# A change to a kernel

A Trainium2 kernel in raw Bass. Each change is traced through the code before it is run; then its result is given, and at the end why.

## The inputs

From the reference program:

~~~python
D_MODEL = 1024
BATCH = 1
SEQ = 256
DEPTH = 2
CHUNK = 64
N_A_LAYERS = DEPTH // 2
N_B_LAYERS = DEPTH - N_A_LAYERS
HEAD_DIM = 64
MIX_WIDTH = D_MODEL
MEM_HEADS = 4
MEM_WIDTH = MEM_HEADS * HEAD_DIM
MIXER_WIDTH = MIX_WIDTH - MEM_WIDTH
POOL_WINDOWS = (2, 4, 8, 16)
POOL_GROUPS = len(POOL_WINDOWS)
POOL_GROUP_WIDTH = MIXER_WIDTH // POOL_GROUPS
ATTN_HEADS = MIXER_WIDTH // HEAD_DIM
KV_HEADS = 4
GQA_GROUP = ATTN_HEADS // KV_HEADS
WINDOW = 128
WINDOW_CHUNKS = WINDOW // CHUNK
ROT_DIM = HEAD_DIM // 4
ROPE_THETA = 500000.0
D_FF = ((8 * D_MODEL // 3 + 127) // 128) * 128
N_MEM = 256
EPS = 1e-6
NEG_INF = -1e30
kernel_name = 'hybrid_pool_swa_sink_yoco_encoder'
_drawn_inputs = setup_inputs
def setup_inputs(seed: int = 0) -> dict:
    key = jax.random.key(seed)
    ks = jax.random.split(key, 26)
    def nrm(k, shape, fan_in):
        return jax.random.normal(k, shape, jnp.float32) * (fan_in ** -0.5)
    def gain(k, shape):
        return 1.0 + 0.05 * jax.random.normal(k, shape, jnp.float32)
    start = jax.random.randint(ks[2], (BATCH, 1), 0, 4096, dtype=jnp.int32) * CHUNK
    positions = (start + jnp.arange(SEQ, dtype=jnp.int32)[None, :]).astype(jnp.int32)
    return {
        'x': jax.random.normal(ks[0], (BATCH, SEQ, D_MODEL), jnp.float32),
        'mem': jax.random.normal(ks[1], (BATCH, N_MEM, D_MODEL), jnp.float32),
        'positions': positions,
        'ffn1_norm': gain(ks[3], (DEPTH, D_MODEL)),
        'ffn1_w_gate_up': nrm(ks[4], (DEPTH, D_MODEL, 2 * D_FF), D_MODEL),
        'ffn1_w_down': nrm(ks[5], (DEPTH, D_FF, D_MODEL), D_FF),
        'mix_norm': gain(ks[6], (DEPTH, D_MODEL)),
        'w_in': nrm(ks[7], (DEPTH, D_MODEL, MIX_WIDTH), D_MODEL),
        'w_out': nrm(ks[8], (DEPTH, MIX_WIDTH, D_MODEL), MIX_WIDTH),
        'pool_w': nrm(ks[9], (N_A_LAYERS, POOL_GROUPS, POOL_GROUP_WIDTH, POOL_GROUP_WIDTH), POOL_GROUP_WIDTH),
        'pool_scale': gain(ks[10], (N_A_LAYERS, MIXER_WIDTH)),
        'attn_q_norm': gain(ks[11], (N_B_LAYERS, HEAD_DIM)),
        'attn_sinks': 0.5 * jax.random.normal(ks[12], (N_B_LAYERS, ATTN_HEADS), jnp.float32),
        'kv_norm': gain(ks[13], (D_MODEL,)),
        'w_kv': nrm(ks[14], (D_MODEL, 2 * KV_HEADS * HEAD_DIM), D_MODEL),
        'k_norm': gain(ks[15], (HEAD_DIM,)),
        'mem_norm': gain(ks[16], (DEPTH, D_MODEL)),
        'w_mem_kv': nrm(ks[17], (DEPTH, D_MODEL, 2 * MEM_WIDTH), D_MODEL),
        'mem_q_norm': gain(ks[18], (DEPTH, HEAD_DIM)),
        'mem_k_norm': gain(ks[19], (DEPTH, HEAD_DIM)),
        'ffn2_norm': gain(ks[20], (DEPTH, D_MODEL)),
        'ffn2_w_gate_up': nrm(ks[21], (DEPTH, D_MODEL, 2 * D_FF), D_MODEL),
        'ffn2_w_down': nrm(ks[22], (DEPTH, D_FF, D_MODEL), D_FF),
    }
def setup_inputs(seed=0):
    import zlib
    import numpy as np
    out = dict(_drawn_inputs(seed))
    spreads = {}
    factors = {'attn_q_norm': 8.0,
     'attn_sinks': 8.0,
     'kv_norm': 7.912,
     'k_norm': 8.0,
     'mem_norm': 8.0,
     'mem_q_norm': 8.0,
     'mem_k_norm': 8.0}
    for name, (base, spread) in spreads.items():
        noise = np.random.default_rng([zlib.crc32(name.encode()), seed]).standard_normal(out[name].shape)
        drawn = base * np.exp(spread * noise) if base else spread * noise
        out[name] = __import__('jax').numpy.asarray(drawn.astype(out[name].dtype))
    for name, factor in factors.items():
        out[name] = (out[name] * factor).astype(out[name].dtype)
    return out
~~~

## The kernel

This version passes the check below. Parts that the changes do not touch are left out, as marked.

~~~python
from contextlib import ExitStack
import numpy as np
import concourse.bass as bass
from concourse import mybir
F32 = mybir.dt.float32
F32R = mybir.dt.float32r
I32 = mybir.dt.int32
ALU = mybir.AluOpType
ACT = mybir.ActivationFunctionType
AX = mybir.AxisListType
P = 128
D = 1024
S = 256
NT = S // P
KC = D // P
# ... lines 16 to 18 left out
HD = 64
MIXER = 768
NHA = MIXER // HD
KVH = 4
GQA = NHA // KVH
MEMH = 4
GROUPS = 4
GW = MIXER // GROUPS
GC = GW // 2
WINDOWS = (2, 4, 8, 16)
CHUNK = 64
# ... lines 30 to 34 left out
SLOTS = 3
WARM_PRODUCTS = (6, 4)
MAGIC = 1.5 * 2.0 ** 23
SUM_BANK = 0
GU_BANK = 4
TR_BANK = 6
FIRST_BANKS = ((SUM_BANK, SUM_BANK + 1), (SUM_BANK + 2, SUM_BANK + 3))
RS_BANK = SUM_BANK + 1
KV_BANK = GU_BANK + 2
def two_pi_parts():
    a = np.floor(2 * np.pi * 2 ** 9) / 2 ** 9
    b = np.floor((2 * np.pi - a) * 2 ** 22) / 2 ** 22
    return float(a), float(b), float(2 * np.pi - a - b)
STAGES = [("ffn0", 0), ("mkv0", 2), ("z0b", 2), ("z0a", 2), ("out0", 4), ("ffn1", 0), ("kv", 2),
          ("ffn2", 0), ("z1a", 2), ("mkv1", 2), ("z1b", 2), ("out1", 4), ("ffn3", 0)]
COLUMN_HALF = {"mkv0": 0, "mkv1": 0, "kv": 0, "z0a": 0, "z0b": 1, "z1a": 0, "z1b": 1}
def weight_slots():
    used = [0] * SLOTS
    base = 0
    units = {}
    for name, n in STAGES:
        if n == 0:
# ... lines 57 to 60 left out
            units[name, "gate"] = [(a, used[a]), (b, used[b])]
            units[name, "down"] = (c, used[c])
            units[name, "end"] = (a, used[a] + STEPS)
            units[name, 0], units[name, 1] = units[name, "gate"]
# ... lines 65 to 68 left out
        else:
            for m in range(n):
                x = (base + m) % SLOTS
                units[name, m] = (x, used[x])
                used[x] += 1
            base += n
    return units
UNIT = weight_slots()
# ... lines 77 to 79 left out
def column_units(name, n):
    return (UNIT[name, n], UNIT[name, 2 + n]) if name.startswith("out") else (UNIT[name, 0], UNIT[name, 1])
# ... lines 82 to 98 left out
QUERY_BANK = (6, 7, 1, 3)
ROUNDS = [("mem", 0, 0, MEMH, 2 * P), ("mem", 1, 0, MEMH, 2 * P),
          ("band", 0, 0, 8, P), ("band", 1, 0, 8, P), ("band", 0, 8, 4, P), ("mem", 0, 0, MEMH, 2 * P),
          ("band", 1, 8, 4, P), ("mem", 1, 0, MEMH, 2 * P)]
LAYER_ROUNDS = [(0, 2), (2, 8)]
TURNED_ROUNDS = 4
ACT_COPIED = 2
Z_ORDER = [(0, 1), (0, 0), (1, 0), (1, 1)]
# ... lines 107 to 122 stand in the diff
    t = np.arange(S)
    band = np.zeros((S, GROUPS, S), np.float32)
    for g, w in enumerate(WINDOWS):
        count = np.where(t < EARLY, np.minimum(t + 1, w), 1)
        share = np.where(t < EARLY, 1.0, 1.0 / w)
        inside = (t[:, None] <= t[None, :]) & (t[:, None] > t[None, :] - w)
# ... lines 129 to 134 stand in the diff
        "c_ident": ident,
        "c_band0": np.ascontiguousarray(band[0:P]),
        "c_band1": np.ascontiguousarray(band[P:S, :, P:S]),
        "c_early": np.ascontiguousarray(early[list(POOL_PLACES)].transpose(1, 0, 2).astype(np.float32)),
        "c_inv_freq": inv_freq,
    }
def encoder_kernel(nc, a, out):
    with ExitStack() as ctx:
# ... lines 143 to 146 left out
        ps = ctx.enter_context(nc.psum_tensor("ps", [P, 8, 512], F32))
        w_raw = [sb(f"w_raw{s}", [P, 4, 512]) for s in range(SLOTS)]
        w_hi = [sb(f"w_hi{s}", [P, 4, 512], F32R) for s in range(SLOTS)]
        w_lo = [sb(f"w_lo{s}", [P, 4, 512], F32R) for s in range(SLOTS)]
# ... lines 151 to 153 left out
        mem_blocks = z[:, :, :].rearrange("p t d -> p (t d)").rearrange("p (k t) -> p k t", t=S)
        key_blocks = ycat[:, 0, 0:NT * KVH * HD].rearrange("p (t c) -> p t c", t=NT)
        key_rows = ycat[:, 1, :].rearrange("p (n t) -> p n t", n=KVH)
        both = sb("mainT", [P, KC, 2, S], F32R)
        tr_hi = {n: sb(f"{n}T_hi", [P, KC, S], F32R) for n in ("side", "y")}
        tr_lo = {n: sb(f"{n}T_lo", [P, KC, S], F32R) for n in ("side", "y")}
        tr_hi["main"], tr_lo["main"] = both[:, :, 0, :], both[:, :, 1, :]
        zp_hi, zp_lo = (x["y"][:, :, :].rearrange("p k t -> p (k t)")[:, 0:NT * MIXER].rearrange("p (t d) -> p t d", t=NT)
                        for x in (tr_hi, tr_lo))
        gate_up_f = sb("gate_up_f", [P, 2, 2, S])
# ... lines 164 to 172 left out
        mem_turned = [x[:, :, :].rearrange("p t n -> p (t n)").rearrange("p (k t) -> p k t", t=S) for x in (kv_sb, mkv_sb)]
        kT = sb("kT", [P, KVH, S])
        mkT = sb("mkT", [P, MEMH // 2, S])
        mqT = sb("mqT", [P, MEMH // 2, S])
# ... lines 177 to 179 left out
        pool_w = shared[:, 1536:1536 + POOL_CHUNKS * GW].rearrange("p (k d) -> p k d", d=GW)
        pool_scale = shared[:, 3072:3072 + POOL_CHUNKS]
        qT = shared[:, 0:8 * S].rearrange("p (n t) -> p n t", n=8)
        probs = sb("probs", [P, 2, SOFT])
        pT = sb("pT", [P, 2, SOFT])
        gain_rows = [pT[0:FIRST_GAINS * KC, 0, 0:P], pT[0:(GAINS - FIRST_GAINS) * KC, 0, P:2 * P]]
        squares = probs[:, 1, :]
        rs_rows = pT[:, 1, 0:S]
        pooled_first = kv_sb[:, :, :].rearrange("p t n -> p (t n)").rearrange("p (k t) -> p k t", t=S)
        pooled_last = kT[:, 0:2, :]
        pooledT = {k: pooled_first[:, i, :] if i < 4 else pooled_last[:, i - 4, :] for i, k in enumerate(POOL_PLACES)}
# ... lines 191 to 226 left out
        first_landed = [sem(f"first_landed{k}") for k in range(KC)]
# ... lines 228 to 236 left out
        lo_ready = [sem(f"lo_ready{s}") for s in range(SLOTS)]
# ... lines 238 to 279 left out
        pooled_done = sem("pooled_done")
        pooled_ready = sem("pooled_ready")
        pool_y_done = sem("pool_y_done")
# ... lines 283 to 344 left out
        def head_view(name):
            src = {"mk": mkv_sb[:, :, 0:MEMH * HD], "k": kv_sb[:, :, 0:KVH * HD], "mq": z[:, :, MIXER:D]}[name[:-1]]
# ... lines 347 to 366 left out
        def scale_view(r):
# ... lines 368 to 372 left out
            first = 8 * t + (4 if kind == "mem" else 0)
# ... lines 374 to 393 left out
        def pool_out(k):
            return ps[:, POOL_OUT_BANK[k], 0:S]
# ... lines 396 to 402 left out
        def _(sp):
# ... lines 404 to 410 left out
            def load(unit, b, parts, turn=0):
                s, c = unit
                if not isinstance(turn, int) or c + turn > 0:
                    sp.wait_ge(lo_ready[s], (c + turn) * 2 + (b - 1))
                for dst, src in parts:
                    sp.dma_start(dst, src).then_inc(raw_landed[s][b], 16)
# ... lines 417 to 423 left out
            def load_down(name, i, unit=None, halves=(0, 1)):
                turn = i if unit is None else 0
# ... lines 426 to 461 left out
            for k in range(4, KC):
                load_first(k)
            for name, n in STAGES:
                if n == 0:
# ... lines 466 to 472 left out
                    load_down(name, STEPS - 1, UNIT[name, "end"])
# ... lines 474 to 484 left out
            for e in range(2):
                sp.wait_ge(h_ready[1][1], 6 + e)
                cols = slice(512 + e * 256, 512 + (e + 1) * 256)
# ... lines 488 to 490 left out
        def _(pool):
            step = [0]
            def link(ins):
                step[0] += 1
                ins.then_inc(pool_step, 1)
                pool.wait_ge(pool_step, step[0])
            def row_roots(name):
                for t in range(NT):
                    c = SUMS.index(name) * NT + t
                    pool.wait_ge(row_summed, c + 1)
                    link(nc.gpsimd.tensor_scalar(row_ms[:, c:c + 1], row_ss[:, c:c + 1], 1.0 / D, EPS, ALU.mult, ALU.add))
                    nc.gpsimd.tensor_tensor(row_rs[:, c:c + 1], row_ms[:, c:c + 1], minus_half[:, 0:1],
                                            ALU.pow).then_inc(row_scaled, 1)
            def head_roots(entry):
                name, t = (entry, None) if isinstance(entry, str) else entry
                x = HEADNORMS.index(name)
                cols = slice(0, 8) if t is None else slice(8 * t, 8 * t + 8)
                pool.wait_ge(head_summed, head_no(entry))
                share, eps = (1.0, EPS * HD) if "q" in name else (1.0 / HD, EPS)
                link(nc.gpsimd.tensor_scalar(head_ms[:, x, cols], head_ss[:, x, cols], share, eps, ALU.mult, ALU.add))
                nc.gpsimd.tensor_tensor(head_rs[:, x, cols], head_ms[:, x, cols], minus_half[:, 0:8],
                                        ALU.pow).then_inc(head_scaled, 1)
            nc.gpsimd.memset(warm[:, :], 0.0).then_inc(warm_ready, 1)
            link(nc.gpsimd.memset(minus_half[:, :], -0.5))
            nc.gpsimd.memset(table_scratch[:, :], 0.0).then_inc(ones_ready, 1)
            nc.gpsimd.memset(head_gain_col[0:ROT, 2:3], 1.0).then_inc(ones_ready, 1)
            nc.gpsimd.memset(head_gain_col[0:ROT, 4:5], 1.0).then_inc(ones_ready, 1)
            pool.wait_ge(ones_ready, 3)
# ... lines 519 to 524 stand in the diff
                (pos_i[:, 1:2], a["positions"][0, P:S].rearrange("(p o) -> p o", o=1)),
# ... lines 526 to 532 stand in the diff
                (head_gain_col[HD:P, 0:1], a["mem_k_norm"][0].rearrange("(p o) -> p o", o=1)),
                (head_gain_col[0:HD, 1:2], a["mem_q_norm"][0].rearrange("(p o) -> p o", o=1)),
                (head_gain_col[HD:P, 1:2], a["mem_q_norm"][0].rearrange("(p o) -> p o", o=1)),
                (head_gain_col[ROT:HD, 2:3], a["k_norm"][ROT:HD].rearrange("(p o) -> p o", o=1)),
                (head_gain_col[HD + ROT:P, 2:3], a["k_norm"][ROT:HD].rearrange("(p o) -> p o", o=1)),
                (head_gain_col[0:HD, 3:4], a["mem_k_norm"][1].rearrange("(p o) -> p o", o=1)),
# ... lines 539 to 545 left out
                (sinks[:, :], a["attn_sinks"][0].partition_broadcast(P)),
            ]
            for name, first, n in GAIN_ROWS[1:]:
                src = a[name].rearrange("l (k p) -> (l k) p", p=P) if n == 2 else a[name].rearrange("(k p) -> k p", p=P)
                row = (first - FIRST_GAINS) * KC
                pool.dma_start(gain_rows[1][row:row + n * KC, :], src).then_inc(gains_landed[1], 16)
            row_roots("H0")
            assert len(small) == SMALL_LOADS
            mem_tokens = a["mem"][0].rearrange("(i f) c -> f i c", f=BLOCK)
            for e in range(SMALL_LOADS // 4):
                pool.wait_ge(gu_done, 3 + e)
                for dst, src in small[4 * e:4 * e + 4]:
                    pool.dma_start(dst, src).then_inc(consts_landed, 16)
                if e < KC // 2:
                    for k in (2 * e, 2 * e + 1):
                        for q in range(BLOCKS):
                            cols = slice(k * P + q * BLOCK, k * P + (q + 1) * BLOCK)
                            pool.dma_start(mem_blocks[q * BLOCK:(q + 1) * BLOCK, k, :].rearrange("f (i c) -> f i c", c=BLOCK),
                                           mem_tokens[:, :, cols]).then_inc(mem_blocks_landed, 16)
# ... lines 565 to 567 left out
            pool.wait_ge(consts_landed, 16 * SMALL_LOADS)
# ... lines 569 to 575 left out
            pool.wait_ge(head_ready, HEADREADY.index("k1") + 1)
            for i in range(BLOCKS):
                for j in range(BLOCKS):
                    src = key_blocks[i * BLOCK:(i + 1) * BLOCK, :, :].rearrange("p t (n c) -> p n t c", n=KVH)
                    dst = key_rows[j * BLOCK:(j + 1) * BLOCK, :, :].rearrange("p n (t c) -> p n t c", t=NT)
                    c = j % 2 * BLOCK
                    for n in range(KVH):
                        pool.dma_start(dst[:, n, :, i * BLOCK:(i + 1) * BLOCK],
                                       src[:, n, :, c:c + BLOCK]).then_inc(keys_landed, 16)
# ... lines 585 to 592 left out
        def _(act):
            def high(stage, unit, j, halves=(0, 1), turn=0):
                s, c = unit
                landings = 32 if s == UNIT["ffn0", 1][0] else 0
                for b in halves:
                    act.wait_ge(raw_landed[s][b], (c + turn) * 32 + landings)
                    if not isinstance(turn, int) or c + turn > 0:
                        act.wait_ge(weights_used[s], (c + turn) * 2 + (b - 1))
                    if stage not in WEIGHT_GAIN:
                        ins = nc.scalar.copy(half(w_hi[s], b), half(w_raw[s], b))
                    else:
                        for kk in (2 * b, 2 * b + 1):
                            g = WEIGHT_GAIN[stage] * KC + 4 * j + kk
                            ins = nc.scalar.activation(w_hi[s][:, kk, :], w_raw[s][:, kk, :], ACT.Copy,
                                                       scale=gain_col[:, g:g + 1])
                    ins.then_inc(hi_ready[s], 1)
            def high_first(k):
                s, _ = FIRST_UNIT[k // 4]
                act.wait_ge(first_landed[k], 16)
                nc.scalar.copy(w_hi[s][:, k % 4, :], w_raw[s][:, k % 4, :]).then_inc(hi_ready[s] if k % 2 else first_hi, 1)
# ... lines 613 to 620 left out
            def high_unit(name, m, halves=(0, 1)):
                high(name, UNIT[name, m], unit_part(name, m)[1], halves)
            def row_sum(name, t):
                src = ycat if name == "M" else h
# ... lines 625 to 638 left out
            def split(name, t, b):
                if name in SCALES:
                    act.wait_ge(scaled[t][b], scale_no(name, t, b))
                    src = scaled_view(t, b)
                elif name == "M":
                    act.wait_ge(mem_blocks_turned, b + 1)
                    src = turned_view(name, t, b)
                elif (name, b) == ("Y1", 0):
                    act.wait_ge(o_done, 2 * (LAYER_ROUNDS[1][0] + t + 1))
                    src = turned_view(name, t, b)
                else:
                    act.wait_ge(turned[t][b], turn_no(name, b))
                    src = turned_view(name, t, b)
                nc.scalar.copy(tr_hi[SPLIT_INTO.get(name, "main")][:, 4 * b:4 * b + 4, t * P:(t + 1) * P],
                               src).then_inc(split_hi[t][b], 1)
            def parts(f, c, fb):
# ... lines 655 to 663 left out
                nc.scalar.copy(gate_up_f[:, :, fb, :],
                               ps[:, GU_BANK + 2 * fb:GU_BANK + 2 * fb + 2, S:2 * S]).then_inc(parts_copied, 1)
# ... lines 666 to 668 left out
            def scale_rows(f):
                act.wait_ge(rs_turned, f + 1)
                nc.scalar.copy(rs_rows, ps[:, RS_BANK, 0:S]).then_inc(rs_ready, 1)
# ... lines 672 to 692 left out
            def ffn(f, norm, after, behind=None):
# ... lines 694 to 696 left out
                def first_step():
                    if f == 0:
# ... lines 699 to 702 left out
                        nc.scalar.copy(gain_col[:, FIRST_GAINS * KC:GAINS * KC],
                                       ps[:, RS_BANK, S:S + (GAINS - FIRST_GAINS) * KC]).then_inc(gains_ready, 1)
# ... lines 705 to 764 left out
            def head_copy(y):
                name, bank, g = HEADTS[y]
                if y == 0:
                    act.wait_ge(consts_landed, 16 * SMALL_LOADS)
                    act.wait_ge(ones_ready, 5)
                act.wait_ge(head_turned, y + 1)
                src, dst = ps[:, bank, :], mqT if name == "mq0" else mkT
# ... lines 772 to 776 left out
            def query_copy(n, t):
                i = QUERIES.index((n, t))
                act.wait_ge(q_turned, i + 1)
                src = ps[:, QUERY_BANK[i], :].rearrange("p (n t) -> p n t", n=4)
# ... lines 781 to 787 left out
            def z_copy(l, n, t):
# ... lines 789 to 793 left out
                scale, src, cols = row_scale(norm, t), ps[:, z_bank(l, t, n), :], slice(n * 512, (n + 1) * 512)
# ... lines 795 to 809 left out
            def memory_high(t):
                act.wait_ge(o_done, 2 * (t + 1))
                nc.scalar.copy(tr_hi["y"][:, POOL_CHUNKS:KC, t * P:(t + 1) * P], memory_out(t)).then_inc(y_hi_ready, 1)
            def pool_high(i):
                k = POOL_OUT[i]
                act.wait_ge(pool_y_done, POOL_OUT_DONE[i])
# ... lines 816 to 839 left out
            nc.scalar.copy(gain_col[:, 0:FIRST_GAINS * KC], ps[:, TR_BANK, 0:FIRST_GAINS * KC]).then_inc(gains_ready, 1)
# ... lines 841 to 851 left out
            for k in range(4, KC):
                high_first(k)
            row_sum("H0", 0)
            high("ffn0", UNIT["ffn0", 1], 1, (0,), turn=1)
# ... lines 856 to 886 left out
            high_unit("out0", 0)
            head_copy(0)
            head_copy(1)
            z_copy(0, 0, 0)
            table_of(ACT.Exp)
            exponentials(0)
# ... lines 893 to 898 stand in the diff
                        nc.scalar.copy(pooledT[left][rows, :],
                                       ps[rows, SUM_BANK + i, c * S:(c + 1) * S]).then_inc(pooled_ready, 1)
                else:
                    place = POOL_PLACES.index(left)
                    nc.scalar.copy(pooled_first[:, place:place + 2, :],
                                   ps[:, SUM_BANK + i, :].rearrange("p (k t) -> p k t", k=2)).then_inc(pooled_ready, 1)
            high_unit("out0", 1)
# ... lines 906 to 909 left out
            high_unit("out0", 2)
            table_of(ACT.Silu)
            high_unit("out0", 3)
# ... lines 913 to 919 left out
            for t in range(NT):
                product_done(act, t, kv_done, 1, UNIT["kv", 1])
# ... lines 922 to 965 left out
        def _(dve):
            step_count = [0]
            def link(ins):
                step_count[0] += 1
                ins.then_inc(dve_step, 1)
                dve.wait_ge(dve_step, step_count[0])
            def low(stage, unit, j, halves=(0, 1), turn=0):
                s, c = unit
                for b in halves:
                    dve.wait_ge(hi_ready[s], (c + turn) * 2 + (b + 1))
                    if stage not in WEIGHT_GAIN:
                        ins = nc.vector.tensor_tensor(half(w_lo[s], b), half(w_raw[s], b), half(w_hi[s], b).bitcast(F32),
                                                      ALU.subtract)
                    else:
                        for kk in (2 * b, 2 * b + 1):
                            g = WEIGHT_GAIN[stage] * KC + 4 * j + kk
                            ins = nc.vector.scalar_tensor_tensor(
                                out=w_lo[s][:, kk, :], in0=w_raw[s][:, kk, :], scalar=gain_col[:, g:g + 1],
                                in1=w_hi[s][:, kk, :].bitcast(F32), op0=ALU.mult, op1=ALU.subtract)
                    ins.then_inc(lo_ready[s], 1)
            def low_first(k):
# ... lines 987 to 991 left out
                nc.vector.tensor_tensor(w_lo[s][:, k % 4, :], w_raw[s][:, k % 4, :], w_hi[s][:, k % 4, :].bitcast(F32),
                                        ALU.subtract).then_inc(lo_ready[s] if k % 2 else first_lo, 1)
# ... lines 994 to 1028 left out
            def split_gained(part):
# ... lines 1030 to 1033 left out
                for kk in range(2):
                    k = 2 * part + kk
                    ins = nc.vector.scalar_tensor_tensor(
# ... lines 1037 to 1042 left out
            def mem_turns():
                dve.wait_ge(mem_blocks_landed, 16 * KC * BLOCKS)
# ... lines 1045 to 1178 left out
            def head_sums(name):
# ... lines 1180 to 1184 left out
                nc.vector.tensor_reduce(head_ss[:, HEADNORMS.index(name), 0:n], sq, AX.X, ALU.add).then_inc(head_summed, 1)
# ... lines 1186 to 1203 left out
            def query_turn(n, t):
# ... lines 1205 to 1208 left out
                turn_pairs(v, 8, slice(t, t + 1), rot["q"]).then_inc(q_ready, 1)
# ... lines 1210 to 1215 left out
            def gained_tables():
                dve.wait_ge(rope_ready, 1)
                for first, i in ((0, 0), (8, 1)):
                    for place, (table, half_no) in enumerate(((6, 0), (7, 1), (6, 1), (7, 0))):
                        g = rot_gain[:, i, half_no * RH:(half_no + 1) * RH].unsqueeze(1).to_broadcast([P, NT, RH])
                        ins = nc.vector.tensor_tensor(rope[:, first + place, :, :], rope[:, table, :, :], g, ALU.mult)
                link(ins)
            def rope_tables():
                dve.wait_ge(consts_landed, 16 * SMALL_LOADS)
# ... lines 1225 to 1245 left out
                nc.vector.tensor_scalar(to_cos, to_cos, float(np.pi / 2), None, ALU.add).then_inc(angle_ready, 1)
# ... lines 1247 to 1293 left out
            def output(r):
                kind, t, h0, nh, width = ROUNDS[r]
                base = h0 * HD + (MIXER if kind == "mem" else 0)
# ... lines 1297 to 1302 left out
            def pool_split_out(name, after):
                r = SUM_STAGES.index("out0")
# ... lines 1305 to 1319 left out
            def attention_split_out(name, after):
                r = SUM_STAGES.index("out1")
# ... lines 1322 to 1348 left out
            split("H0", 0, 1)
            split("H0", 1, 1)
            low_first(3)
            low_first(4)
            low_first(5)
            low_first(6)
# ... lines 1355 to 1361 stand in the diff
                    nc.vector.tensor_tensor(part[:, :, 0:EARLY], part[:, :, 0:EARLY], early_share[:, first:first + n, :],
                                            ALU.mult).then_inc(pooled_shared, 1)
            def memory_low(t):
                cols = slice(t * P, (t + 1) * P)
                dve.wait_ge(y_hi_ready, t + 1)
                nc.vector.tensor_tensor(tr_lo["y"][:, POOL_CHUNKS:KC, cols], memory_out(t),
                                        tr_hi["y"][:, POOL_CHUNKS:KC, cols].bitcast(F32),
                                        ALU.subtract).then_inc(y_lo_ready, 1)
            def pool_split_low(i):
                k = POOL_OUT[i]
                dve.wait_ge(y_hi_ready, NT + i + 1)
                nc.vector.scalar_tensor_tensor(out=tr_lo["y"][:, k, :], in0=pool_out(k), scalar=pool_scale[:, k:k + 1],
                                               in1=tr_hi["y"][:, k, :].bitcast(F32), op0=ALU.mult,
                                               op1=ALU.subtract).then_inc(y_lo_ready, 1)
            def pool_low(n, t):
                cols = slice(0, 512) if n == 0 else slice(512, MIXER)
                dve.wait_ge(row_scaled, row_scaled_no("H2", t))
                dve.wait_ge(z_ready, Z_ORDER.index((0, n)) * NT + t + 1)
# ... lines 1380 to 1383 left out
            mkv0 = (mkv_sb, mkv_done, mkv_ready, 0, "mkv0", "M", GU_BANK)
# ... lines 1385 to 1396 left out
            low_unit("out0", 0)
# ... lines 1398 to 1406 left out
            low_unit("out0", 1)
# ... lines 1408 to 1411 left out
            low_unit("out0", 2)
            low_unit("out0", 3)
# ... lines 1414 to 1486 left out
        def _(pe):
            def turn(name, src, t, b):
# ... lines 1489 to 1519 left out
            def gate_products(units, k, fb, tile, start, stop):
                tokens = slice(0, S) if tile is None else slice(tile * P, (tile + 1) * P)
                if stop:
                    for j in range(2):
                        short_product(units, k, fb, j, tokens)
                    for j in range(2):
                        mm = long_product(units, k, fb, j, tokens, stop=True)
                    return mm
                for j in range(2):
                    long_product(units, k, fb, j, tokens, start=start)
                for j in range(2):
                    mm = short_product(units, k, fb, j, tokens)
                return mm
            def first_high(k, blocks):
# ... lines 1534 to 1544 left out
                for fb in blocks:
                    for j in range(2):
                        cols = slice(j * FB + fb * P, j * FB + (fb + 1) * P)
                        pe.matmul(ps[:, GU_BANK + 2 * fb + j, :], w_hi[s][:, k % 4, cols],
                                  both[:, k, :, :].rearrange("p c t -> p (c t)"), start=k == 0, stop=False)
            def first_low(k, blocks):
                s, _ = FIRST_UNIT[k // 4]
                if blocks[0] == 0:
                    if k % 2:
                        pe.wait_ge(lo_ready[s], k % 4 // 2 + 1)
                    else:
                        pe.wait_ge(first_lo, k // 2 + 1)
                for fb in blocks:
                    for j in range(2):
                        cols = slice(j * FB + fb * P, j * FB + (fb + 1) * P)
                        mm = pe.matmul(ps[:, GU_BANK + 2 * fb + j, 0:S], w_lo[s][:, k % 4, cols], both[:, k, 0, :],
                                       start=False, stop=k == KC - 1)
                if blocks[-1] == 1 and k % 2 == 1:
                    mm.then_inc(weights_used[s], 1)
                if blocks == (0,) and k == KC - 1:
# ... lines 1565 to 1568 left out
            def first_step():
# ... lines 1570 to 1580 left out
                for fb in range(2):
                    for k in range(5, KC):
                        first_piece(k, (fb,))
                pe.wait_ge(gains_landed[1], 16 * (len(GAIN_ROWS) - 1))
                pe.transpose(ps[:, RS_BANK, S:S + (GAINS - FIRST_GAINS) * KC], gain_rows[1],
                             ident[0:(GAINS - FIRST_GAINS) * KC, 0:(GAINS - FIRST_GAINS) * KC]).then_inc(gains_turned, 1)
                turn_scales(0, "H0")
            def three(dst, x_hi, x_lo, wh, wl, start, stop):
# ... lines 1589 to 1595 stand in the diff
                    if hook is not None:
                        hook(k)
                    if wait_src and kk == 0:
                        pe.wait_ge(split_lo[t][k // 4], split_no(split_name))
# ... lines 1600 to 1606 stand in the diff
            def projection(name, src, split_name, bank, done, t, hook=None):
                mm = product((UNIT[name, 0], UNIT[name, 1]), 0, t, ps[:, bank, :], src, split_name, True, hook)
                if t == 0:
                    mm.then_inc(done, 1)
            def late_tile(name):
                def hook(k):
# ... lines 1613 to 1615 left out
                return hook
            def ffn(f, norm, after, first_hook=None):
                name = f"ffn{f}"
                gate = UNIT[name, "gate"]
                c0 = f * STEPS
                def gate_up_low(c, chunks=tuple(range(KC))):
                    if not isinstance(c, int) or c > 0:
                        pe.wait_ge(up_summed, (c0 + c) * 2 - 1)
                    for i, k in enumerate(chunks):
                        s, used = gate[k // 4]
                        if k % 2 == 0:
                            pe.wait_ge(lo_ready[s], (used + c) * 2 + (k % 4 // 2 + 1))
                        before = chunks[i - 1]
# ... lines 1629 to 1634 left out
                        elif i < KC - 1:
# ... lines 1636 to 1645 left out
                def gate_up_high(c, chunks=tuple(range(KC))):
                    if not isinstance(c, int) or c > 0:
                        pe.wait_ge(up_summed, (c0 + c) * 2)
                    for k in chunks:
                        for j in range(2):
                            if k == chunks[-1]:
                                short_product(gate, k, 1, j)
                                mm = long_product(gate, k, 1, j, stop=True)
                            else:
                                long_product(gate, k, 1, j, start=k == chunks[0])
# ... lines 1656 to 1658 left out
                def first_gate_up(hook):
                    def weights(k):
                        s, used = gate[k // 4]
                        if k % 2 == 0:
                            pe.wait_ge(lo_ready[s], used * 2 + (k % 4 // 2 + 1))
                    for t in range(NT):
                        pe.wait_ge(split_lo[t][0], split_no(norm))
                    for fb in range(2):
                        if (name, fb) == ("ffn2", 1):
                            pe.wait_ge(kv_ready, NT)
                        for k in range(KC // 2):
# ... lines 1670 to 1688 left out
                def down(c, fc, first=False, closes=False):
# ... lines 1690 to 1692 left out
                    pe.wait_ge(lo_ready[s], (used + c) * 2 + (fc + 1))
# ... lines 1694 to 1705 left out
                def end_bank(t, n):
                    s, used = UNIT[name, "end"]
                    for fc in range(2):
                        if (t, n) == (0, 0):
                            pe.wait_ge(lo_ready[s], used * 2 + (fc + 1))
# ... lines 1711 to 1728 left out
                chunks = (4, 5, 6, 7, 0, 1, 2, 3) if f == 0 else tuple(range(KC))
# ... lines 1730 to 1754 left out
            def turn_heads(y):
# ... lines 1756 to 1759 left out
                else:
                    pe.wait_ge(head_ready, HEADREADY.index(name) + 1)
# ... lines 1762 to 1829 left out
            def turned_values(r):
# ... lines 1831 to 1837 left out
                for q in range(nh // 2):
                    for w in range(2):
                        g = (h0 + 2 * q + w) // GQA * HD
                        rows, first = slice(w * HD, (w + 1) * HD), (w * nh // 2 + q) * P
# ... lines 1842 to 1844 left out
                        else:
                            pe.matmul(dst[rows, q, 0:CHUNK], v_mixed[:, g:g + HD], pT[:, r % 2, first:first + CHUNK],
                                      start=True, stop=True)
                            mm = pe.matmul(dst[rows, q, CHUNK:P], v, pT[:, r % 2, first + CHUNK:first + P],
# ... lines 1849 to 1851 left out
            def values(r):
                kind, t, h0, nh, width = ROUNDS[r]
                for n, w, q, head in slots(r):
# ... lines 1855 to 1858 left out
                    if kind == "mem":
                        v = mkv_sb[:, :, 256 + head * HD:256 + (head + 1) * HD]
                        for b in range(2):
                            j = (2 * n + b) * P
                            for i in range(2):
                                tokens = slice(i * CHUNK, (i + 1) * CHUNK)
# ... lines 1865 to 1868 left out
                        continue
# ... lines 1870 to 1872 left out
                    early = pe.matmul(dst[0:CHUNK, :], turned_probs[:, 0:CHUNK], v if t == 0 else v_mixed[:, g:g + HD],
                                      start=True, stop=True)
                    late = pe.matmul(dst[CHUNK:P, :], turned_probs[:, CHUNK:P], v, start=True, stop=True)
                    if last:
                        early.then_inc(o_done, 1)
                        late.then_inc(o_done, 1)
            def turn_y(l, t, b):
                turn(f"Y{l}", ycat, t, b)
            def pooled():
                pe.wait_ge(band_ready, 3)
                reach = P + EARLY
                for i, (left, right) in enumerate(POOL_BANKS):
                    if left == right:
                        pe.wait_ge(pool_lo_ready, NT if i == 0 else 2 * NT)
                        pair = left // 3
                        dst = ps[:, SUM_BANK + i, :].rearrange("p (g t) -> p g t", g=2)
                        near, far = band0_r[pair], band1_r[:, 2 * pair:2 * pair + 2, :]
                        cols = slice(left * P, (left + 1) * P)
                        pe.matmul(dst, zp_hi[:, 0, cols], near, start=True, stop=False)
                        pe.matmul(dst[:, :, 0:reach], zp_lo[:, 0, cols], near[:, :, 0:reach], start=False, stop=False)
                        pe.matmul(dst[:, :, P:S], zp_hi[:, 1, cols], far, start=False, stop=False)
                        mm = pe.matmul(dst[:, :, P:S], zp_lo[:, 1, cols], far, start=False, stop=True)
                    else:
                        for c, k in enumerate((left, right)):
                            pe.wait_ge(pool_lo_ready, NT if k == 5 else 2 * NT)
                            g = k * P // GW
                            dst = ps[:, SUM_BANK + i, c * S:(c + 1) * S]
                            near, far = band0_r[g // 2][:, g % 2, :], band1_r[:, g, :]
                            cols = slice(k * P, (k + 1) * P)
                            pe.matmul(dst, zp_hi[:, 0, cols], near, start=True, stop=False)
                            pe.matmul(dst[:, 0:reach], zp_lo[:, 0, cols], near[:, 0:reach], start=False, stop=False)
                            pe.matmul(dst[:, P:S], zp_hi[:, 1, cols], far, start=False, stop=False)
                            mm = pe.matmul(dst[:, P:S], zp_lo[:, 1, cols], far, start=False, stop=True)
                    mm.then_inc(pooled_done, 1)
            def pool_products():
                low, high, everything = slice(0, HD), slice(HD, P), slice(0, P)
                def part(k, rows, cols, dst, start=False, stop=False):
# ... lines 1910 to 1929 stand in the diff
                def hook(k):
                    for where, (t, b) in at.items():
                        if k == int(where[1:]):
                            turn_h(after, t, b)
                return hook
            def pool_out_ends(after):
                out_part(0, 0, 0, 1)
                out_part(0, 1, 0, 1, turning(after, k6=(0, 0)))
                out_part(0, 0, 1, 1, turning(after, k6=(1, 0)))
                out_part(0, 1, 1, 1, turning(after, k6=(0, 1)))
            def attention_out_ends(after, first, second):
                out_part(1, 0, 0, 1, first)
                out_part(1, 0, 1, 1, second)
                out_part(1, 1, 0, 1, turning(after, k5=(0, 0), k7=(0, 1)))
                out_part(1, 1, 1, 1, turning(after, k5=(1, 0)))
            def end_tile(name):
                def hook(k):
                    if k == 3:
                        turn_h(name, 1, 1)
                return hook
            pe.wait_ge(warm_ready, 1)
            def keep_warm(n):
                for _ in range(n):
                    pe.matmul(ps[:, GU_BANK, :], warm[:, 0:P], warm[:, :], start=True, stop=True)
# ... lines 1954 to 1956 left out
            pe.transpose(ps[:, TR_BANK, 0:FIRST_GAINS * KC], gain_rows[0],
                         ident[0:FIRST_GAINS * KC, 0:FIRST_GAINS * KC]).then_inc(gains_turned, 1)
# ... lines 1959 to 1962 left out
            projection("mkv0", "side", "M", GU_BANK, mkv_done, 0, late_tile("H2"))
            projection("mkv0", "side", "M", GU_BANK + 1, mkv_done, 1)
# ... lines 1965 to 1980 left out
            projection(*z0a, z_bank(0, 1, 0), z_done, 1, memory_scores)
            turn_probs(0)
            turn_probs(1)
            pooled()
            memory_values(0)
# ... lines 1986 to 1993 stand in the diff
            out_part(0, 1, 1, 0)
            pool_out_ends("H3")
            ffn(1, "H3", "H45", end_tile("H3"))
            projection("kv", "y", "K45", KV_BANK, kv_done, 0, late_tile("H45"))
            projection("kv", "y", "K45", KV_BANK + 1, kv_done, 1)
# ... lines 1999 to 2024 left out
            projection(*mkv1, SUM_BANK, mkv_done, 0, first_queries)
            projection(*mkv1, SUM_BANK + 1, mkv_done, 1, first_scores)
# ... lines 2027 to 2088 left out
~~~

## The check

Each version is built for the chip and then run in the instruction-level simulator with its race detector on. The run must end, and the outputs must be finite and agree with the reference within bounds. A version can fail by a data race, a semaphore race, a deadlock, NaN or inf, wrong values, a read of memory that it has not written, or a refusal by the build. The simulator fills memory that was never written with NaN and refuses most reads of bytes that still belong to an earlier tile.

## Change 1, to the kernel above

~~~diff
--- before.py
+++ after.py
@@ -107,16 +107,17 @@
 ROUND_BANK = (6, 4, 4, 6, 4, 6, 4, 6)
 TURN_BANK = {("H0", 0, 1): 0, ("H0", 1, 1): 2,
           ("Y1", 0, 0): 0, ("Y1", 0, 1): 3, ("Y1", 1, 0): 2, ("Y1", 1, 1): 7}
-SMALL_LOADS = 28
+SMALL_LOADS = 31
 BLOCK = 32
 BLOCKS = P // BLOCK
 EARLY = max(WINDOWS)
 POOL_CHUNKS = MIXER // P
 POOL_BANKS = ((4, 4), (5, 3), (1, 1), (0, 2))
 POOL_PLACES = (0, 2, 5, 3, 1, 4)
-POOL_OUT = (0, 2, 3, 5, 1, 4)
-POOL_OUT_DONE = (4, 4, 4, 4, 8, 8)
-POOL_OUT_BANK = (SUM_BANK, SUM_BANK + 2, SUM_BANK + 1, GU_BANK + 1, SUM_BANK + 3, GU_BANK + 3)
+SWAPPED = 4
+POOL_OUT = (1, 4, 0, 2, 3, 5)
+POOL_OUT_DONE = (2, 4, 5, 6, 7, 8)
+POOL_OUT_BANK = (SUM_BANK + 2, SUM_BANK, SUM_BANK + 3, GU_BANK + 1, SUM_BANK + 1, GU_BANK + 3)
 SOFT = 1024
 def shape_constants():
     ident = np.eye(P, dtype=np.float32)
@@ -129,6 +130,7 @@
         band[:, g, :] = inside * share - (t[:, None] == t[None, :]) * count
     group = np.arange(MIXER).reshape(POOL_CHUNKS, P) // GW
     early = 1.0 / np.minimum(np.arange(EARLY) + 1, np.array(WINDOWS)[group][:, :, None])
+    early[SWAPPED] = np.roll(early[SWAPPED], HD, axis=0)
     expo = -np.arange(0, ROT, 2, dtype=np.float32) / np.float32(ROT)
     inv_freq = (500000.0 ** expo.astype(np.float64)).astype(np.float32)
     return {
@@ -519,6 +521,7 @@
             nc.gpsimd.memset(head_gain_col[HD:HD + ROT, 2:3], 1.0).then_inc(ones_ready, 1)
             nc.gpsimd.memset(head_gain_col[HD:HD + ROT, 4:5], 1.0).then_inc(ones_ready, 1)
             pool.wait_ge(ones_ready, 5)
+            pool_rows = a["pool_w"][0].rearrange("g c d -> (g c) d")
             small = [
                 (inv_freq[:, :], a["c_inv_freq"].partition_broadcast(P)),
                 (pos_i[:, 0:1], a["positions"][0, 0:P].rearrange("(p o) -> p o", o=1)),
@@ -526,7 +529,10 @@
                 (band0, a["c_band0"]),
                 (band1, a["c_band1"]),
                 (early_share[:, :, :], a["c_early"]),
-                (pool_w, a["pool_w"][0].rearrange("g c d -> (g c) d").rearrange("(k p) d -> p k d", p=P)),
+                (pool_w[:, 0:SWAPPED, :], pool_rows[0:SWAPPED * P, :].rearrange("(k p) d -> p k d", p=P)),
+                (pool_w[HD:P, SWAPPED, :], pool_rows[SWAPPED * P:SWAPPED * P + HD, :]),
+                (pool_w[0:HD, SWAPPED, :], pool_rows[SWAPPED * P + HD:(SWAPPED + 1) * P, :]),
+                (pool_w[:, SWAPPED + 1, :], pool_rows[(SWAPPED + 1) * P:MIXER, :]),
                 *((pool_scale[:, k:k + 1], a["pool_scale"][0, k * P:(k + 1) * P].rearrange("(p o) -> p o", o=1))
                   for k in range(POOL_CHUNKS)),
                 (head_gain_col[0:HD, 0:1], a["mem_k_norm"][0].rearrange("(p o) -> p o", o=1)),
@@ -893,6 +899,8 @@
             exponentials(1)
             z_copy(0, 0, 1)
             for i, (left, right) in enumerate(POOL_BANKS):
+                if left == SWAPPED:
+                    continue
                 act.wait_ge(pooled_done, i + 1)
                 if left == right:
                     for c, rows in enumerate((slice(0, HD), slice(HD, P))):
@@ -1355,7 +1363,11 @@
             low_first(7)
             ffn(0, "H0", "H2")
             def pooled_share():
-                dve.wait_ge(pooled_ready, 6)
+                i = POOL_BANKS.index((SWAPPED, SWAPPED))
+                dve.wait_ge(pooled_done, i + 1)
+                nc.vector.tensor_copy(pooledT[SWAPPED][HD:P, :], ps[0:HD, SUM_BANK + i, 0:S])
+                link(nc.vector.tensor_copy(pooledT[SWAPPED][0:HD, :], ps[HD:P, SUM_BANK + i, S:2 * S]))
+                dve.wait_ge(pooled_ready, 4)
                 dve.wait_ge(consts_landed, 16 * SMALL_LOADS)
                 for part, first in ((pooled_last, 4), (pooled_first, 0)):
                     n = part.shape[1]
@@ -1589,7 +1601,7 @@
                 pe.matmul(dst, x_hi, wh, start=start, stop=False)
                 pe.matmul(dst, x_hi, wl, start=False, stop=False)
                 return pe.matmul(dst, x_lo, wh, start=False, stop=stop)
-            def product(units, turn, t, dst, src, split_name, wait_src, hook=None, chunks=range(KC)):
+            def product(units, turn, t, dst, src, split_name, wait_src, hook=None, chunks=range(KC), first=0):
                 for k in chunks:
                     s, c = units[k // 4]
                     kk = k % 4
@@ -1600,7 +1612,7 @@
                     if t == 0 and kk % 2 == 0:
                         pe.wait_ge(lo_ready[s], (c + turn) * 2 + (kk // 2 + 1))
                     mm = three(dst, tr_hi[src][:, k, t * P:(t + 1) * P], tr_lo[src][:, k, t * P:(t + 1) * P],
-                               w_hi[s][:, kk, :], w_lo[s][:, kk, :], k == 0, k == KC - 1)
+                               w_hi[s][:, kk, :], w_lo[s][:, kk, :], k == first, k == KC - 1)
                     if t == NT - 1 and kk % 2 == 1:
                         mm.then_inc(weights_used[s], 1)
                 return mm
@@ -1910,20 +1922,24 @@
                     return pe.matmul(dst, pool_w[rows, k, cols], pooledT[k][rows, :], start=start, stop=stop)
                 pe.wait_ge(pooled_shared, 2)
                 for k in (0, 3):
-                    part(k, everything, slice(0, P), pool_out(k), start=True)
-                    part(k + 2, everything, slice(HD, GW), pool_out(k + 2), start=True)
-                for k in (0, 3):
-                    part(k + 1, low, slice(0, P), pool_out(k), stop=True).then_inc(pool_y_done, 1)
-                    part(k + 1, high, slice(HD, GW), pool_out(k + 2), stop=True).then_inc(pool_y_done, 1)
-                for k in (0, 3):
                     part(k, everything, slice(P, GW), pool_out(k + 1)[low, :], start=True)
                     part(k + 2, everything, slice(0, HD), pool_out(k + 1)[high, :], start=True)
                 for k in (0, 3):
-                    part(k + 1, low, slice(P, GW), pool_out(k + 1)[low, :], stop=True).then_inc(pool_y_done, 1)
-                    part(k + 1, high, slice(0, HD), pool_out(k + 1)[high, :], stop=True).then_inc(pool_y_done, 1)
+                    even, odd = (high, low) if k + 1 == SWAPPED else (low, high)
+                    part(k + 1, even, slice(P, GW), pool_out(k + 1)[low, :], stop=True).then_inc(pool_y_done, 1)
+                    part(k + 1, odd, slice(0, HD), pool_out(k + 1)[high, :], stop=True).then_inc(pool_y_done, 1)
+                for k in (0, 3):
+                    even, odd = (high, low) if k + 1 == SWAPPED else (low, high)
+                    part(k + 1, even, slice(0, HD), pool_out(k)[low, :], start=True)
+                    part(k + 1, odd, slice(P, GW), pool_out(k + 2)[high, :], start=True)
+                    part(k + 1, even, slice(HD, P), pool_out(k)[high, :], start=True)
+                    part(k + 1, odd, slice(HD, P), pool_out(k + 2)[low, :], start=True)
+                for k in (0, 3):
+                    part(k, everything, slice(0, P), pool_out(k), stop=True).then_inc(pool_y_done, 1)
+                    part(k + 2, everything, slice(HD, GW), pool_out(k + 2), stop=True).then_inc(pool_y_done, 1)
             def out_part(l, t, n, j, hook=None, chunks=None):
                 mm = product(column_units(f"out{l}", n), 0, t, ps[:, SUM_BANK + 2 * t + n, :], "y", f"Y{l}", l == 1, hook,
-                             chunks or range(4 * j, 4 * j + 4))
+                             chunks or range(4 * j, 4 * j + 4), chunks[0] if chunks else 0)
                 if t == 0 and j == 1:
                     mm.then_inc(sum_done, 1)
             def turning(after, **at):
@@ -1986,8 +2002,11 @@
             memory_values(1)
             pool_products()
             def first_chunks(k):
+                if k == 1:
+                    s, c = UNIT["out0", 0]
+                    pe.wait_ge(lo_ready[s], c * 2 + 1)
                 pe.wait_ge(y_lo_ready, NT + POOL_OUT.index(k) + 1)
-            out_part(0, 0, 0, 0, first_chunks, (0, 2, 3, 1))
+            out_part(0, 0, 0, 0, first_chunks, (1, 0, 2, 3))
             out_part(0, 0, 1, 0)
             out_part(0, 1, 0, 0)
             pe.wait_ge(y_lo_ready, NT + POOL_CHUNKS)
~~~

### Trace

1. The hunks in order.
 - Constants: `SMALL_LOADS` 28 to 31; `SWAPPED = 4`; new `POOL_OUT`, `POOL_OUT_DONE` and `POOL_OUT_BANK`.
 - `shape_constants`: `early[4]` is rolled by 64 along its partition axis.
 - Pool queue: a `pool_rows` view, and the single `pool_w` load becomes four loads in `small`, feeding `consts_landed`.
 - ACT: the copy loop over `POOL_BANKS` skips (4, 4), so `pooled_ready` gets fewer increments.
 - DVE `pooled_share`: two cross-half copies from PSUM bank 0 into `pooledT[4]`, then a wait on `pooled_ready` of 4.
 - PE `product`: a `first` argument chooses the starting chunk.
 - PE `pool_products`: new order of parts, banks and `pool_y_done` increments. `out_part` passes `first`.
 - PE `first_chunks`: a `lo_ready` wait at k = 1, and chunk order (1, 0, 2, 3).

2. Banks per chunk. `pool_out(k)` is `ps[:, POOL_OUT_BANK[k], 0:S]`: chunk 0 in bank 2, 1 in 0, 2 in 3, 3 in 5, 4 in 1, 5 in 7. These are distinct. `out_part` writes banks 0, 1, 2, 3 for (t, n) = (0,0), (0,1), (1,0), (1,1). Can it overwrite an unsplit output? Its first chunk k = 1 waits `y_lo_ready` for NT + 1, which frees bank 0. Chunk 3 has index 4, so NT + 5 frees chunks 1, 4, 0, 2, hence banks 0, 1, 2, 3, before (0,1) begins. The order holds.

3. Completion counts. In the middle loop the increments are 1 and 2 for chunk 1, then 3 and 4 for chunk 4. The last loop gives 5 for chunk 0, 6 for chunk 2, 7 for chunk 3, 8 for chunk 5. `POOL_OUT` (1, 4, 0, 2, 3, 5) against `POOL_OUT_DONE` (2, 4, 5, 6, 7, 8) agrees entry by entry. The Trainium skill's page on TensorE states that matmuls complete in program order, even across array tiles, so the counts are sound.

4. Values of the swapped chunk. Chunk 4 holds channels 512 to 639; group 2 ends at 575. `pooled()` puts groups 2 and 3 side by side in bank 0. `pooledT[SWAPPED][HD:P, :]` takes rows 0:64 of column block 0, which is group 2, and rows 0:64 take group 3. `pool_w[HD:P, SWAPPED, :]` takes rows 512 to 575 and the low half 576 to 639. The halves match. `early[4]` is rolled by 64 before the `POOL_PLACES` gather, so the shares follow too. For k + 1 = 4, `even` is `high`, the rows of group 2. Consistent.

5. Output pieces. For k = 0, `pool_out(0)` low takes columns 0:64 and high takes 64:128 from chunk 1's even rows. Then `part(0, everything, 0:P)` adds to both. `pool_out(2)` low takes 64:128 and high 128:192, and `HD:GW` adds in the same layout. Are the flags safe? Each `start=True` clears a bank's bits only in the quadrants written; low is quadrants 0 and 1, high 2 and 3. The later full-height part finds every bit set by a start and adds. Different row tiles in the 64 by 64 section write banks 2 and 3, or 5 and 7. In bank 0, and in bank 1, two row tiles meet but in different quadrants, while the measured collision on the Trainium skill's PSUM page is per bank and quadrant. No fault is established there.

6. The DVE copies. Input and output start at partition 0 or 64 with 64 rows, one PSUM input each, fp32 written to SBUF. Is the first copy finished when `link` of the second passes? The second reads PSUM from quadrant 2 after quadrant 0, so by the Vector page's held rule it starts on the chip only after earlier Vector work finishes; for the check, `link` waits for the increment of the later copy on the same engine, which likely covers the first. The wait `pooled_done >= 1` follows the PE write of bank 0, index 0 in `POOL_BANKS`. ACT at that time reads banks 1 to 3. ACT's increments are 1 for (5, 3), 2 for (1, 1), 1 for (0, 2), in total 4, which is the new threshold. `pool_products` still starts behind `pooled_shared` of 2, after every pooled bank was read. Any earlier use of `kT` would be in left-out lines.

7. `product` order. For `out_part(0, 0, 0, 0, ...)` chunk 1 starts (`k == first`), and 0, 2, 3 accumulate. Chunk 1 has kk = 1, where the loop itself does not wait; the hook supplies `lo_ready` of c*2 + 1 before the first matmul. Chunks 0 and 2 wait in the loop. Calls without `chunks` pass 0, so j = 0 starts at k = 0 and j = 1 never starts. That closes.

8. The loads. `small` lost one entry and gained four, so 28 becomes 31 and `assert len(small) == SMALL_LOADS` holds. Are all 31 issued? The issue loop is `for e in range(SMALL_LOADS // 4)` with `for dst, src in small[4 * e:4 * e + 4]`. Before: 28 // 4 = 7 trips, 7 * 4 = 28, all of them. After: 31 // 4 = 7 trips again. Trip e = 0 issues entries 0 to 3, trip 3 issues 12 to 15, trip 6 issues 24 to 27. Entries 28, 29 and 30, among them the `sinks` load that closes the list, are not issued by this loop.

9. Consequence. Each issued load adds 16 to `consts_landed`, so the printed loop brings it to 28 * 16 = 448. The waits ask for `16 * SMALL_LOADS` = 496: on Pool after the loop, in ACT's `head_copy(0)`, in DVE's `rope_tables` and in `pooled_share`. Could another line supply the missing 48? Lines 565 to 567 lie between the loop and Pool's wait and are left out; no printed line issues a remainder, and the old count, a multiple of four, needed none. On the printed lines the semaphore stops at 448. Pool blocks at its wait, so its later `keys_landed` transfers never issue. ACT blocks in `head_copy(0)`, DVE in its own wait, and PE then starves on `pooled_shared`.

10. Weighing. The bank reassignment, half swap, thresholds and start flags all check out. The fault met first, and on every schedule, is the floor division: 31 loads are expected and 28 issued. Nothing is read early, since every wait for the total holds the readers back, so no wrong value or NaN precedes it. The forecast is a hang on `consts_landed`, with the left-out lines 565 to 567 as the one remaining doubt.

Verdict before the run: it deadlocks (chance of passing: 24 in 100).

### Result

The version deadlocked.

~~~text
DeadlockException: Deadlock detected!
simulate(): machine quiescent with 53 timeline(s) still parked — deadlock:
  core 0 I-1270: parked on SemWait { wait: SyncWait { sync_type: semaphore, id: 108, ant_name: Some("consts_landed"), wait_mode: sem_ge_imm, wait_value: Some(496), wait_reg: None }, receive_overhead_ns: 4 }
  core 0 I-235: parked on SemWait { wait: SyncWait { sync_type: semaphore, id: 144, ant_name: Some("lo_ready2"), wait_mode: sem_ge_imm, wait_value: Some(27), wait_reg: None }, receive_overhead_ns: 0 }
  core 0 I-2425: parked on SemWait { wait: SyncWait { sync_type: semaphore, id: 211, ant_name: Some("score_done"), wait_mode: sem_ge_imm, wait_value: Some(2), wait_reg: None }, receive_overhead_ns: 7 }
  core 0 I-4040: parked on SemWait { wait: SyncWait { sync_type: semaphore, id: 197, ant_name: Some("headT_ready"), wait_mode: sem_ge_imm, wait_value: Some(2), wait_reg: None }, receive_overhead_ns: 29 }
[cut]
~~~

## Trying a fix

Steps 8 and 9 found it: 496 in the `consts_landed` line is 16 * 31, and the loop issues 28 loads for 448. The other parked lines likely follow from it. The last trip has to take the remainder, which needs no eighth `gu_done` wait.

~~~diff
--- before.py
+++ after.py
@@ -561,5 +561,5 @@
             for e in range(SMALL_LOADS // 4):
                 pool.wait_ge(gu_done, 3 + e)
-                for dst, src in small[4 * e:4 * e + 4]:
+                for dst, src in small[4 * e:(4 * e + 4 if e + 1 < SMALL_LOADS // 4 else SMALL_LOADS)]:
                     pool.dma_start(dst, src).then_inc(consts_landed, 16)
                 if e < KC // 2:
~~~

Trips 0 to 5 issue 24 loads and trip 6 issues 7, so all 31 land and the count reaches 496. No load moves before the `gu_done` wait of its old trip. The remaining risk is a second fault behind the hang, in the half swap, the new banks or left-out lines; the printed bank, threshold and start-flag counts agree, so passing is likely. Chance of passing: 87 in 100.

The patched version passed the check.

The run confirms that with all 31 loads issued the version ends with right values, half swap and new banks included; it was not run on a chip. The patch cures the fault: the three missing entries are really loaded, behind the last trip's `gu_done` wait, and no wait is added or loosened. No part of the change is given up. Rounding the trip count up to 8 would add a wait for `gu_done` of 10, and the lines that raise that semaphore are not printed.

## Why change 1 failed

The deciding rule comes from the code's own arithmetic: a wait for the landings of N loads needs all N issued, and a floor-divided trip count drops the remainder. The same loop stood in the passing kernel, protected because 28 is a multiple of 4. A chip would hang too (not run): nothing printed would add the missing increments.

The trace in hindsight. The forecast was right, and by the real cause. Steps 8 and 9 decided it, and their numbers recount correctly. Two clauses of step 9 are guesses. The first is "PE then starves on `pooled_shared`". The printed order puts `projection(*z0a, z_bank(0, 1, 0), z_done, 1, memory_scores)` before `pool_products()`, and a park on `headT_ready` for 2 is shown, so PE likely stopped earlier. The second is "DVE in its own wait": no shown line ties the park on `consts_landed` to DVE, and the park on `score_done` for 2 may be DVE's. Step 9 also rested on left-out lines 565 to 567; the park at 496 shows that they supply no full remainder. The patched version passes with the rest of the change in it, which settles the value and order questions of steps 2 to 7 for the simulator only. No second fault was named, and none showed.

To carry over. When a change alters the length of a list that is issued in groups by a floor-divided trip count, recompute trips times group size against the total that the waits expect; an assertion on the list's length does not show that every entry is issued.
